# A change to a kernel

A Trainium2 kernel in raw Bass. Each change is traced through the code before it is run; then its result is given, and at the end why.

## The inputs

From the reference program:

~~~python
D_MODEL = 1024
BATCH = 1
SEQ = 256
DEPTH = 2
N_HEADS = 16
HEAD_DIM = 64
ATTN_DIM = N_HEADS * HEAD_DIM
ROT_DIM = HEAD_DIM // 4
ROPE_THETA = 500000.0
D_FF = 2816
FFN_RESIDUAL_WEIGHT = 0.5
N_A_LAYERS = DEPTH // 2
N_B_LAYERS = DEPTH - N_A_LAYERS
DILATION_PAIRS = ((128, 1), (512, 4), (2048, 16))
MOBA_BLOCK = 256
MOBA_TOPK = 3
MOBA_Q_CHUNK = 32
RMS_EPS = 1e-6
N_HEADS_2 = D_MODEL // HEAD_DIM
N_A = max(1, DEPTH // 2)
N_B = DEPTH - N_A
DECAY_LORA = 64
AAA_LORA = 64
MV_LORA = 32
GATE_LORA = 160
N_GROUPS = 4
EXP_PER_GROUP = 8
N_EXPERTS = N_GROUPS * EXP_PER_GROUP
TOP_K = 2
D_EXPERT = 512
EXPERT_BLOCK = 128
Q_BLOCK = 128
DEEPNORM_ALPHA = (2 * DEPTH) ** 0.25
DEEPNORM_BETA = (8 * DEPTH) ** -0.25
LN_EPS = 1e-5
GN_EPS = 64e-5
QK_EPS = 1e-6
_drawn_inputs = setup_inputs
def setup_inputs(seed=0):
    out = dict(first_inputs(seed))
    for name, value in second_inputs(seed + 1).items():
        if name != "x":
            out[name + "_2"] = value
    return out
def setup_inputs(seed=0):
    import zlib
    import numpy as np
    out = dict(_drawn_inputs(seed))
    spreads = {}
    factors = {'ffn1_norm': 2.936,
     'mix_norm': 4.013,
     'ffn2_norm': 3.53,
     'kv_norm': 5.969,
     'ada_b_2': 3.335,
     'rw_w1_2': 8.0,
     'rw_w2_2': 8.0,
     'rw_a0_2': 3.789,
     'rw_a1_2': 4.847,
     'rw_a2_2': 4.551,
     'rw_kk_2': 7.821,
     'rw_ka_2': 4.831,
     'rw_gn_g_2': 7.006,
     'rw_gn_b_2': 5.946,
     'kv_ada_w_2': 4.991,
     'kv_ada_b_2': 8.0,
     'kv_knorm_2': 8.0,
     'fx_qnorm_2': 8.0,
     'moe_bgrp_2': 5.873,
     'moe_bexp_2': 8.0}
    for name, (base, spread) in spreads.items():
        noise = np.random.default_rng([zlib.crc32(name.encode()), seed]).standard_normal(out[name].shape)
        drawn = base * np.exp(spread * noise) if base else spread * noise
        out[name] = __import__('jax').numpy.asarray(drawn.astype(out[name].dtype))
    for name, factor in factors.items():
        out[name] = (out[name] * factor).astype(out[name].dtype)
    return out
~~~

## The kernel

This version passes the check below. Parts that the changes do not touch are left out, as marked.

~~~python
from contextlib import ExitStack, contextmanager
import numpy as np
import concourse.bass as bass
from concourse import mybir
F32 = mybir.dt.float32
F32R = mybir.dt.float32r
I32 = mybir.dt.int32
U32 = mybir.dt.uint32
ALU = mybir.AluOpType
ACT = mybir.ActivationFunctionType
AX = mybir.AxisListType
P = 128
SEQ, D = 256, 1024
TB = SEQ // P
KC = D // P
H, HD = 16, 64
DFF = 2816
SLAB = 256
NSLAB = DFF // SLAB
# ... lines 20 to 23 left out
UNIT = 2048
BANK = 512
# ... lines 26 to 91 left out
class Cursor:
# ... lines 93 to 100 left out
    def take(self, dmas=1):
        return self._at(self.pos % R, dmas)
# ... lines 103 to 111 left out
        for _ in range(EXPERT_UNITS):
# ... lines 113 to 119 left out
        self.i = None
        self.pos += (n - 1) * per
        for x in range(span):
            self.lots[x] += (n - 1) * 16 * (per // span)
# ... lines 124 to 132 stand in the diff
    return 3 * s + 4 if s < NSLAB - 1 else 3 * s + 2
# ... lines 134 to 140 stand in the diff
    PROJ_AT[_name] = _b
    _b += _k
    for _ in range(_k):
        PROJ_DONE.append(_sums)
# ... lines 145 to 147 left out
TRANS = ["ffn0", "mix_a", "q_a", "k_a", "o_a", "ffn1", "kv", "ffn2", "mix_b", "k_b", "q_b", "o_b", "ffn3",
         "mix_r", "y_r", "moe0", "kv_f", "k_f", "q_f", "o_f", "moe1"]
SHIFTED = {"moe0": (0, "f0"), "kv_f": (1, "kv"), "mix_f": (1, "m1"), "moe1": (2, "f1")}
ROWS = ["final_norm", "sh_m0", "sc_m0", "w0", "a0", "k_k", "k_a", "r_k", "gn_g", "gn_b", "gt_m0", "ln_g0", "ln_b0",
        "gt_f0", "ln_g1", "ln_b1", "gt_m1", "ln_g2", "ln_b2", "gt_f1", "ln_g3", "ln_b3"]
NROW = 6
ROW_SLOT = [0, 1, 2, 3, 4, 5, 0, 1, 2, 3, 4, 5, 4, 5, 4, 0, 4, 5, 4, 5, 4, 0]
# ... lines 155 to 168 stand in the diff
def build(nc, A, out):
    ctx = ExitStack()
    with ctx:
        place = {}
# ... lines 173 to 176 left out
        def twin(name, shape):
            return nc.alloc_sbuf_tensor_at(name + "_r", shape, F32R, offset=place[name])
# ... lines 179 to 185 left out
        B = [sb(f"B{i}", [P, TB, D]) for i in range(10)]
        cols = sb("cols", [P, 2 * len(SHIFTED) + 7, KC])
        def cst(name, *shape):
            a, n = CONST_AT[name]
            v = const[:, a:a + n]
            if len(shape) == 2:
                v = v.rearrange("p (a b) -> p a b", a=shape[0])
            return v
# ... lines 194 to 196 left out
        def factor(name, k):
            return cols[:, 2 * list(SHIFTED).index(name), k:k + 1]
        def shift(name, k):
            return cols[:, 2 * list(SHIFTED).index(name) + 1, k:k + 1]
        ident = cst("ident")
        bank = [ctx.enter_context(nc.psum_tensor(f"bank{i}", [P, BANK], F32)) for i in range(8)]
        Xn = B[0]
        Q, K, V = B[1], B[2], B[3]
        QT = B[4][:].rearrange("p a (b c) -> p (a b) c", c=SEQ)
        KT = B[5][:].rearrange("p a (b c) -> p (a b) c", c=SEQ)
# ... lines 207 to 240 left out
        lo, mix_t = lo_mix[:, 0:D], lo_mix[:, D:2 * D]
        def tiny(i, n):
            return small_s[:, i:i + n]
# ... lines 244 to 246 left out
        rms_m, rms_r, rms_i = [[tiny(6 * i + 2 * j, 2) for i in range(2)] for j in range(3)]
        sq = tiny(92, 4).rearrange("p (h e) -> p h e", h=TB)
        at_neg = [tiny(16 + 2 * i, 2) for i in range(4)]
        at_sum = tiny(24, 2 * H).rearrange("p (t h) -> p t h", t=TB)
        at_inv = [tiny(i, 8).rearrange("p (t h) -> p t h", t=TB) for i in (56, 240)]
        rows = sb("rows", [P, NROW, D])
# ... lines 253 to 258 stand in the diff
        once = [B[7][:].rearrange("p a b -> p (a b)"), B[1][:].rearrange("p a b -> p (a b)"),
                nc.alloc_sbuf_tensor_at("B4_B5", [P, UNIT], F32, offset=place["B4"] + 4 * D)[:]]
        def panel(slot):
            return ring[:, slot, :] if slot < R else more[slot - R]
        def hi_gate(s):
            return Br[(1, 0)[s % 2]][:]
        def hi_up(s):
# ... lines 266 to 279 stand in the diff
        mod_w = [wkx[:, D * i:D * (i + 1)] for i in range(3)] + [B[8][:, 1, :]]
        gn_t = [mix_t[:, 0:BANK], mix_t[:, BANK:D]]
        mods = nc.dram_tensor("mod_rows", (len(MODS), MODW), F32, kind="Internal").ap()
        Yacc = B[1]
        XeT = [B[i][:].rearrange("p a (k s) -> p (a k) s", s=4 * CAP) for i in (2, 7)]
        m_h, m_sg = B[3][:, 0, 0:BANK], B[3][:, 0, BANK:2 * BANK]
# ... lines 286 to 308 left out
        ov_hT = m_hT, B[2][:, 0, 0:BANK]
        rt_idx = ctx.enter_context(nc.sbuf_tensor("rt_idx", [P, 16], U32))[:].rearrange("p (t n) -> p t n", t=TB)
        fQ, fK, fV, fG = B[1], B[2], B[3], B[0]
        fx = B[8]
        aug_f, aug_r = fx[:, 1, 0:SEQ], fx[:, 1, SEQ:2 * SEQ]
# ... lines 314 to 319 stand in the diff
            return aug_tiles[h % 2]
        tr_source = {"y_r": B[1], "k_f": fK, "q_f": fQ, "q_a": Q, "k_a": K, "k_b": B[5], "q_b": Q}
        for name in TRANS:
# ... lines 323 to 325 left out
        w_free = sem("w_free")
# ... lines 327 to 332 left out
        row_landed = [sem(f"row_landed{i}") for i in range(NROW)]
        row_free = [sem(f"row_free{i}") for i in range(NROW)]
# ... lines 335 to 351 left out
        tr_dve = sem("tr_dve")
        pj_pe = sem("pj_pe")
        pj_act = sem("pj_act")
        pj_dve = sem("pj_dve")
        sp_hi = sem("sp_hi")
        sp_lo = sem("sp_lo")
        xs_lo = sem("xs_lo")
# ... lines 359 to 426 left out
        fx_landed = sem("fx_landed")
        fx_z1 = sem("fx_z1")
        fx_act = sem("fx_act")
        fx_pe = sem("fx_pe")
# ... lines 431 to 433 left out
        col_set = sem("col_set")
        xm_act = sem("xm_act")
        xm_dve = sem("xm_dve")
# ... lines 437 to 473 left out
            def link(self, ins):
                self.n += 1
                ins.then_inc(self.s, 1)
                self.eng.wait_ge(self.s, self.n)
# ... lines 478 to 480 left out
        def wait_taken(eng, b):
            who, n = PROJ_TAKES[b]
            eng.wait_ge(pj_act if who == "act" else pj_dve, n)
        @block.sync
        def _(sp):
# ... lines 486 to 489 left out
            sp.dma_start(gains[:], A["gains"]).then_inc(in_landed, 16)
            def load(*parts):
                slot, _, pos = cur.take(len(parts))
                sp.wait_ge(w_free, pos)
                for c0, src in parts:
# ... lines 495 to 498 left out
                    sp.dma_start(dst, src).then_inc(w_landed[slot], 16)
            def panels(w):
                for x in range(w.shape[0]):
                    load((0, w[x]))
            def ffn(g, u, d):
                load((0, g[0]))
                load((0, u[0]))
                if cur.pos == 2:
                    sp.dma_start(cs, A["c"]).then_inc(const_landed, 16)
                    sp.dma_start(const[:, P:], A["const"][:, P:]).then_inc(const_landed, 16)
# ... lines 509 to 539 left out
            def moe(l):
# ... lines 541 to 545 left out
                def load_next(i, n):
                    slot, _, pos = cur.take_expert()
                    sp.wait_ge(w_free, pos - MORE)
# ... lines 549 to 552 left out
                def open_slot(t):
                    slot, _, _ = place_of[t]
                    i, n = divmod(opening[t], 12)
                    sp.dma_start(panel(slot), source(i, n)).then_inc(w_landed[slot], 16)
                def open_ring(t):
                    pos = place_of[t][2]
                    sp.wait_ge(w_free, pos if t < MORE_AT else pos - MORE)
# ... lines 560 to 571 left out
                else:
                    sp.wait_ge(at_o, H // 4 * 3)
# ... lines 574 to 578 left out
                if l:
                    sp.wait_ge(pj_pe, PROJ_DONE[PROJ_AT["wo_f"] + 1] + TB)
# ... lines 581 to 591 left out
                with overflowed(sp, l):
                    with sp.Fori(0, N_EXP) as i:
                        sp.wait_ge(ov_step[l], i + 1)
                        for j in range(3):
                            for half in range(2):
# ... lines 597 to 604 stand in the diff
        @block.tensor
        def _(pe):
            cur = Cursor()
            owed = [0]
            pe.sem_inc(w_free, R)
            def unit():
                slot, landed, _ = cur.take()
                pe.wait_ge(w_landed[slot], landed)
                return slot
            def mm(out, lhsT, rhs, start=True, stop=True, signal=None, transpose=False, tile=None):
                if transpose:
                    ins = pe.transpose(out, lhsT, rhs)
                else:
                    ins = pe.matmul(out, lhsT, rhs, start=start, stop=stop, skip_group_check=True)
                if signal is not None:
                    ins.then_inc(signal, 1)
                elif owed[0]:
                    ins.then_inc(w_free, owed[0])
                    owed[0] = 0
# ... lines 624 to 627 left out
            def mod_sums(r):
# ... lines 629 to 633 left out
                for j in range(MODW // BANK):
                    mm(bank[7][32 * j:32 * j + 1, :], cst("upto", TB, SEQ)[:, 0, SEQ - 1:SEQ], mod_acc[r % 2][:, j * BANK:(j + 1) * BANK],
                       signal=mod_pe if j == MODW // BANK - 1 else None)
            def transposes(name):
                n = TRANS_AT[name]
                src = tr_source[name]
# ... lines 640 to 646 left out
                if name == "ffn2":
                    wait_taken(pe, PROJ_AT["kv_b"] + 3)
                pe.wait_ge(tr_src, n + 1)
                for b in range(4):
# ... lines 651 to 654 left out
                    for k in (2 * b, 2 * b + 1):
                        for h in range(TB):
# ... lines 657 to 660 left out
                            mm(tr_bank(name, b)[:, c:c + P], x, ident, transpose=True,
                               signal=tr_pe if k % 2 and h else None)
# ... lines 663 to 667 left out
            def copied(name, c):
                pe.wait_ge(tr_act, 2 * TRANS_AT[name] + 1 + c)
                pe.wait_ge(tr_dve, 2 * TRANS_AT[name] + 1 + c)
            def project(name, lhs, halves=TB, of=None):
                first = PROJ_AT[name]
                for b in range(first, first + PROJ_N[name]):
                    if b >= 2:
                        wait_taken(pe, b - 2)
                    for u in range(2):
                        if of and b == first:
                            copied(of, u)
                        s = unit()
                        w = ring[:, s, :].rearrange("p (k n) -> p k n", k=4)
                        for h in range(halves):
                            for k in range(4):
                                kk = 4 * u + k
# ... lines 684 to 717 stand in the diff
                            for k in range(4):
# ... lines 719 to 725 stand in the diff
                return lambda k, h: buf[:, k, h * P:(h + 1) * P]
            def split(n, x, i):
                x += SPLIT_AT[f"ffn{n}"] + 1
                pe.wait_ge(sp_lo, x if i is None else i * 6 + x)
            def three(out, whi, wlo, xhi, xlo, start, stop, signal=None):
# ... lines 731 to 733 left out
            def first_gate(n, out, hi, w):
                t = slice(0, P)
                for k in range(KC):
                    if k % 4 == 0:
                        copied(f"ffn{n}", k // 4)
                    mm(out, hi[:, k, t], xt_r[:, k, :], k == 0, False)
# ... lines 740 to 746 stand in the diff
                wg, wu, hg, hu = [v.rearrange("p (k n) -> p k n", k=KC)
                                  for v in (ring_r[:, sg, :], ring_r[:, su, :], hi_gate(s), hi_up(s))]
                split(n, gate_unit(s), i)
                gate, up = (wg, hg, 0), (wu, hu, SEQ)
                order = [(0, gate), (1, gate), (0, up), (1, up)] if s == 0 else [(0, gate), (0, up), (1, gate), (1, up)]
                for c, (w, hi, o) in order:
# ... lines 753 to 757 left out
                    if s == 0 and c == 0 and w is wg:
                        first_gate(n, bank[4 + q % 4][:, 0:SEQ], hi, w)
                        if f"ffn{n}" in MODS:
                            pe.wait_ge(mod_take, MODS.index(f"ffn{n}") + 1)
# ... lines 762 to 770 left out
            def down(n, s, i=None):
                u = unit()
                w, hi = [v.rearrange("p (c n) -> p c n", c=2) for v in (ring_r[:, u, :], hi_down(s))]
                q0, last = 2 * (NSLAB * n + s), s == NSLAB - 1
                split(n, down_unit(s), i)
                def add(h, e, c, stop, signal):
                    q, t, d = (q0 + c) % 4, slice(h * P, (h + 1) * P), slice(e * BANK, (e + 1) * BANK)
                    o, first = bank[2 * h + e][:, :], s == 0 and c == 0
# ... lines 779 to 794 left out
            def ffn(n):
# ... lines 796 to 805 left out
            def attention(n, Q_, K_, V_, bias=False):
                g = H // 2 * n
                for i in range(H // 2 + 2):
                    if i < H // 2:
# ... lines 810 to 814 left out
                        for t in range(TB):
                            for par in range(2):
# ... lines 817 to 819 left out
                                mm(o, Q_[q, r, t * P:(t + 1) * P], K_[q, r, 0:n_s], True, not bias,
                                   signal=at_s if t and not bias else None)
# ... lines 822 to 1185 left out
            def s_u(c):
                def step(g):
# ... lines 1188 to 1190 left out
                    for side in range(2):
                        for x, r in rk_pairs(g):
                            for par in range(2):
                                q = slice(HD * par, HD * par + HD)
                                lhs = AR[q, r, 1, t] if side else w[q, x, t]
                                mm(rk_bank(g, par)[t, side * SEQ + x * HD:side * SEQ + (x + 1) * HD], lhs, Z[q, r, :],
                                   signal=rk_pe[g % 2] if par and side and x == 3 else None)
                return step
            def s_z(c):
                def step(g):
                    need(g, f"u_{c}")
                    t, (h, cols) = slice(CH * c, CH * c + CH), rk_cols(g)
                    for x in range(4):
                        for n in range(2):
                            for par in range(2):
# ... lines 1206 to 1208 left out
                                if n:
                                    mm(o, rK[t, h, hc], rV[t, h, hc], False, True,
                                       signal=rk_pe[g % 2] if x == 3 and par else None)
# ... lines 1212 to 1228 left out
            wait_taken(pe, PROJ_AT["qkv_a"] + 5)
# ... lines 1230 to 1264 left out
                rk_wait(pe, "dve", g, "yb")
            transposes("y_r")
            project("wo_r", tokens_of(xt), of="y_r")
            moe(0)
# ... lines 1269 to 1294 stand in the diff
            moe(1)
        @block.scalar
        def _(act):
            def shifted(name, dst, b, o):
                act.wait_ge(col_set, 1)
                for k in (2 * b, 2 * b + 1):
                    ins = act.activation(dst[:, k, :], o[:, (k % 2) * SEQ:(k % 2 + 1) * SEQ], ACT.Identity,
                                         bias=shift(name, k), scale=factor(name, k))
                return ins
            def transposes(name, dst, gain_name=None, scale=1.0):
                n = TRANS_AT[name]
                for b in (0, 2):
                    act.wait_ge(tr_pe, 4 * n + b + 1)
                    if name in SHIFTED:
                        ins = shifted(name, dst, b, bank[4 + b])
                    elif gain_name:
                        for k in (2 * b, 2 * b + 1):
                            ins = act.activation(dst[:, k, :], tr_bank(name, b)[:, (k % 2) * SEQ:(k % 2 + 1) * SEQ],
                                                 ACT.Copy, scale=gain(gain_name, k))
                    else:
                        ins = act.activation(dst[:, 2 * b:2 * b + 2, :], pair_of(bank[4 + b]), ACT.Copy, scale=scale)
                    ins.then_inc(tr_act, 1)
# ... lines 1317 to 1324 left out
            def square(h, e):
                c = slice(e * BANK, (e + 1) * BANK)
                act.activation(Xn[:, h, c], X[:, h, c], ACT.Square, accum_out=sq[:, h, e:e + 1]).then_inc(sq_set, 1)
            def squares(n):
                if n in (2, 5):
                    first = PROJ_AT["wo_a" if n == 2 else "wo_b"]
                    for j in range(2):
                        for h in range(TB):
                            act.wait_ge(pj_dve, PROJ_TAKES[first + j][1] - TB + h + 1)
# ... lines 1334 to 1340 left out
            def root(n):
                if 1 <= n <= len(NORMED):
# ... lines 1343 to 1345 left out
                    act.activation(m, sq[:, :, 1], ACT.Copy, scale=1.0 / D, bias=RMS_EPS).then_inc(sq_sum, 1)
# ... lines 1347 to 1353 left out
                if n < len(NORMED):
                    act.wait_ge(nm_inv, n + 1)
                    act.activation(Xn[:, 1, :], X[:, 1, :], ACT.Copy, scale=rms_i[n % 2][:, 1:2]).then_inc(nm_act, 1)
            def take(name, dst, blocks=None):
                first = PROJ_AT[name]
                for j in blocks or range(PROJ_N[name]):
                    for h in range(TB):
                        act.wait_ge(pj_pe, PROJ_DONE[first + j] + h + 1)
                        act.activation(dst(j, h), bank[2 * ((first + j) % 2) + h][:, :], ACT.Copy).then_inc(pj_act, 1)
            def columns(*bufs):
                return lambda j, h: bufs[j // 2][:, h, (j % 2) * BANK:(j % 2 + 1) * BANK]
# ... lines 1365 to 1368 left out
            def split(hi, back=None):
                slot, landed, pos = cur.take()
                act.wait_ge(w_landed[slot], landed)
                if back:
                    act.wait_ge(w_free, pos - back + R)
                act.activation(hi, ring[:, slot, :], ACT.Copy).then_inc(sp_hi, 1)
# ... lines 1375 to 1391 left out
            def take_split(name, dst):
                n = PROJ_N[name]
                for j in range(n):
                    if j == 0:
                        split(hi_proj(1), 2)
                    if j + 1 < n:
                        split(hi_proj(0), 2)
                    take(name, dst, blocks=(j,))
                    if j + 1 < n:
                        split(hi_proj(1), 2)
# ... lines 1402 to 1432 left out
            def split_out(first, hi_units=hi_proj):
                if first:
                    split(hi_units(0), 2)
                else:
                    for x in range(1, 4):
                        split(hi_units(x % 2), 2 if x > 1 else None)
# ... lines 1439 to 1575 left out
            act.activation(pct[:].rearrange("p k c -> p (k c)"), bank[4][:, 0:32], ACT.Exp).then_inc(rk_f, 1)
            act.wait_ge(rk_c, 2)
            act.wait_ge(xi_set, 6)
            for h in range(TB):
                for n, sc in enumerate((1.0, -1.0)):
                    for j in range(2):
                        act.activation(rE[n][:, h, j * BANK:(j + 1) * BANK], rk_sum(h, j), ACT.Exp,
                                       scale=sc).then_inc(rk_f, 1)
            for h in range(TB):
                act.wait_ge(rk_z, 4 + h)
                act.activation(rE[2][:, h, :], rE[2][:, h, :], ACT.Exp).then_inc(rk_f, 1)
# ... lines 1587 to 1621 left out
            act.activation(hs_root[:, H:2 * H], hs_sum[:, H:2 * H], ACT.Sqrt).then_inc(gn_root, 1)
            transposes("y_r", xt)
            root(7)
# ... lines 1625 to 1660 stand in the diff
            root(9)
            moe(1)
            root(10)
        @block.vector
        def _(dve):
# ... lines 1666 to 1677 left out
            def layer_norm(n, tag, Y_, proj=None, trans=None):
                st = statistics()
                mv = tiny(88, 4).rearrange("p (h s) -> p h s", h=TB)
                if proj:
                    gt = row("gt_" + tag)
                    for j in range(2):
                        c = slice(j * BANK, (j + 1) * BANK)
                        for h in range(TB):
                            b = PROJ_AT[proj] + j
                            dve.wait_ge(pj_pe, PROJ_DONE[b] + h + 1)
                            dve.scalar_tensor_tensor(out=Y_[:, h, c], in0=gt[:, c], scalar=1.0,
                                                     in1=bank[2 * (b % 2) + h][:, :], op0=ALU.add, op1=ALU.mult)\
                                .then_inc(pj_dve, 1)
                            dve.wait_ge(pj_dve, PROJ_TAKES[b][1] - TB + h + 1)
# ... lines 1692 to 1715 left out
            def norm_gain(n):
                g = row(f"ln_g{n}")
                for h in range(TB):
                    ins = dve.tensor_tensor(X[:, h, :], X[:, h, :], g, ALU.mult)
                row_done(ins, f"ln_g{n}")
            def norm_bias(n):
                b = row(f"ln_b{n}")
                for h in range(TB):
                    ins = dve.tensor_tensor(X[:, h, :], X[:, h, :], b, ALU.add)
                row_done(ins, f"ln_b{n}")
            def squares(h, e):
# ... lines 1727 to 1729 left out
            def mean_square(n):
# ... lines 1731 to 1735 left out
                dve.tensor_scalar(rms_m[n % 2], rms_m[n % 2], 1.0 / D, RMS_EPS, ALU.mult, ALU.add).then_inc(rms_ms, 1)
# ... lines 1737 to 1742 left out
            def shifted(name, dst, b, o):
                dve.wait_ge(col_set, 1)
                for k in (2 * b, 2 * b + 1):
                    ins = dve.tensor_scalar(dst[:, k, :], o[:, (k % 2) * SEQ:(k % 2 + 1) * SEQ], factor(name, k),
                                            shift(name, k), ALU.mult, ALU.add)
                return ins
            def transposes(name, dst, gain_name=None, scale=None):
                n = TRANS_AT[name]
                for b in (1, 3):
                    dve.wait_ge(tr_pe, 4 * n + b + 1)
                    if name in SHIFTED:
                        ins = shifted(name, dst, b, bank[4 + b])
                    elif gain_name:
                        for k in (2 * b, 2 * b + 1):
                            ins = dve.tensor_scalar(dst[:, k, :], tr_bank(name, b)[:, (k % 2) * SEQ:(k % 2 + 1) * SEQ],
                                                    gain(gain_name, k), None, ALU.mult)
                    elif scale:
                        ins = dve.tensor_scalar(dst[:, 2 * b:2 * b + 2, :], pair_of(bank[4 + b]), scale, None, ALU.mult)
                    else:
                        ins = dve.tensor_copy(dst[:, 2 * b:2 * b + 2, :], pair_of(bank[4 + b]))
                    ins.then_inc(tr_dve, 1)
# ... lines 1764 to 1767 left out
            def split(n, x, hi, i=None):
                slot, _, _ = cur.take()
                x += SPLIT_AT[n if isinstance(n, str) else f"ffn{n}"] + 1
                dve.wait_ge(sp_hi, x if i is None else i * 6 + x)
                dve.tensor_tensor(ring_r[:, slot, :], ring[:, slot, :], f32(hi), ALU.subtract).then_inc(sp_lo, 1)
            def split_around(n, hi, between):
                slot, _, _ = cur.take()
                dve.wait_ge(sp_hi, SPLIT_AT[n] + 1)
# ... lines 1776 to 1778 left out
                dve.tensor_tensor(ring_r[:, slot, b], ring[:, slot, b], f32(hi[:, b]), ALU.subtract).then_inc(sp_lo, 1)
            def split_units(name, hi_units):
                for x in range(1, PROJ_N[name] * 2):
                    split(name, x, hi_units(x % 2))
            def operand_lo(name, g=None):
                dve.wait_ge(tr_act, 2 * TRANS_AT[name] + 2)
                dve.wait_ge(tr_dve, 2 * TRANS_AT[name] + 2)
                for k in range(KC):
                    ins = dve.scalar_tensor_tensor(out=x_lo(k), in0=tr_bank(name, k // 2)[:, k % 2 * SEQ:(k % 2 + 1) * SEQ],
# ... lines 1788 to 1806 stand in the diff
                t = ff_silu_t[n % 2]
                dve.wait_ge(ff_silu, v(n + 1))
                dve.tensor_tensor(t, t, bank[4 + n % 4][:, SEQ:2 * SEQ], ALU.mult).then_inc(ff_m, 1)
# ... lines 1810 to 1812 left out
                dve.tensor_tensor(ff_lo_t[n % 4], t, f32(ff_h_t[n % 4]), ALU.subtract).then_inc(ff_h, 1)
# ... lines 1814 to 1840 left out
            def ffn(n):
# ... lines 1842 to 1857 left out
            def add_projection(name):
                first = PROJ_AT[name]
                for j in range(2):
                    for h in range(TB):
                        dve.wait_ge(pj_pe, PROJ_DONE[first + j] + h + 1)
                        x = X[:, h, j * BANK:(j + 1) * BANK]
                        dve.tensor_tensor(x, bank[2 * ((first + j) % 2) + h][:, :], x, ALU.add).then_inc(pj_dve, 1)
# ... lines 1865 to 1881 left out
            def attention(n, mask, bias=False):
# ... lines 1883 to 1923 left out
                dve.engine_nop().then_inc(tr_src, 1)
            def split_out(name, first, hi_units=hi_proj):
                for x in ((0,) if first else (1, 2, 3)):
                    split(name, x, hi_units(x % 2))
            def heads(buf, h):
                return buf[:, h, :].rearrange("p (h d) -> p h d", d=HD)
            def head_sums(src, h):
# ... lines 1931 to 1949 stand in the diff
                ins.then_inc(tr_src, 1)
            def hot(e0):
                return dve.tensor_tensor(m_hot.rearrange("p t (e s) -> p t e s", s=CAP),
                                         cst("slots").unsqueeze(1).unsqueeze(1).to_broadcast([P, TB, 4, CAP]),
# ... lines 1954 to 2004 left out
            def moe(l):
# ... lines 2006 to 2014 left out
                def packed(xe, c, o, v):
                    dve.wait_ge(mo_x, v)
                    shifted(f"moe{l}", xe, c, o).then_inc(mo_xd, 1)
# ... lines 2018 to 2315 left out
            def low(b):
                return b[:, 0:SEQ].rearrange("p (x s) -> p x s", s=CH)
# ... lines 2318 to 2409 left out
            dve.tensor_scalar(hs_sum[:, hs], hs_sum[:, hs], 1.0 / HD, GN_EPS, ALU.mult, ALU.add).then_inc(gn_var, 1)
# ... lines 2411 to 2417 left out
            dve.engine_nop().then_inc(tr_src, 1)
            transposes("y_r", xt)
            layer_norm(0, "m0", B[1], proj="wo_r", trans="moe0")
# ... lines 2421 to 2476 stand in the diff
            split_out("wo_f", False, hi_out)
            layer_norm(2, "m1", B[1], proj="wo_f", trans="moe1")
            moe(1)
            layer_norm(3, "f1", Yacc)
        @block.gpsimd
        def _(pool):
# ... lines 2483 to 2499 left out
            def group_norms():
# ... lines 2501 to 2508 left out
                for i in (gn_g, gn_b):
                    pool.wait_ge(row_landed[i % NROW], 16 * (i // NROW + 1))
# ... lines 2511 to 2540 left out
                pool.sem_inc(row_free[gn_g % NROW], 1)
                pool.sem_inc(row_free[gn_b % NROW], 1)
# ... lines 2543 to 2648 left out
    def columns(v):
        return np.asarray(v).reshape(KC, P).T
# ... lines 2651 to 2660 left out
~~~

## The check

Each version is built for the chip and then run in the instruction-level simulator with its race detector on. The run must end, and the outputs must be finite and agree with the reference within bounds. A version can fail by a data race, a semaphore race, a deadlock, NaN or inf, wrong values, a read of memory that it has not written, or a refusal by the build. The simulator fills memory that was never written with NaN and refuses most reads of bytes that still belong to an earlier tile.

## Change 1, to the kernel above

~~~diff
--- before.py
+++ after.py
@@ -124,9 +124,10 @@
 def f32(ap):
     return ap.bitcast(F32)
 SPLIT = [("ffn0", 3 * NSLAB), ("qkv_a", 12), ("wo_a", 4), ("ffn1", 3 * NSLAB), ("kv_b", 8), ("ffn2", 3 * NSLAB),
-         ("q_b", 4), ("wo_b", 4), ("ffn3", 3 * NSLAB), ("kv_f", 8), ("qg_f", 8), ("wo_f", 4)]
+         ("q_b", 4), ("wo_b", 4), ("ffn3", 3 * NSLAB), ("wk_f", 4), ("wq_f", 4), ("wg_f", 4), ("wv_f", 4),
+         ("wo_f", 4)]
 SPLIT_AT = {n: sum(k for _, k in SPLIT[:i]) for i, (n, _) in enumerate(SPLIT)}
-SPLIT_NO = {n: i for i, (n, _) in enumerate(SPLIT)}
+LOW_NO = {n: i for i, (n, _) in enumerate(x for x in SPLIT if x[0] not in ("wg_f", "wv_f"))}
 def gate_unit(s):
     return 3 * s - 1 if s else 0
 def down_unit(s):
@@ -134,7 +135,8 @@
 PROJ = [("qkv_a", 6, "act"), ("wo_a", 2, "dve"), ("kv_b", 4, "act"), ("q_b", 2, "act"), ("wo_b", 2, "dve"),
         ("lora_w", 2, "dve"), ("lora_a", 2, "dve"),
         ("rwkv_k", 2, "act"), ("rwkv_r", 2, "act"), ("rwkv_v", 2, "act"),
-        ("wo_r", 2, "dve"), ("kv_f", 4, "act"), ("forget", 1, "dve"), ("qg_f", 4, "act"), ("wo_f", 2, "dve")]
+        ("wo_r", 2, "dve"), ("wk_f", 2, "act"), ("forget", 1, "dve"), ("wq_f", 2, "act"), ("wg_f", 2, "act"),
+        ("wv_f", 2, "act"), ("wo_f", 2, "dve")]
 PROJ_AT, PROJ_TAKES, PROJ_DONE, _b = {}, [], [], 0
 _taken, _sums = {"act": 0, "dve": 0}, 0
 for _name, _k, _eng in PROJ:
@@ -155,14 +157,14 @@
 ROW_TURN = [ROW_SLOT[:i].count(x) for i, x in enumerate(ROW_SLOT)]
 PAIRS = N_EXP // 2
 EXPERT_UNITS = 12 * PAIRS - len(ONCE)
-MOE_AT = [SPLIT_AT["kv_f"] + 20, SPLIT_AT["kv_f"] + 20 + EXPERT_UNITS + 20]
+MOE_AT = [SPLIT_AT["wk_f"] + 20, SPLIT_AT["wk_f"] + 20 + EXPERT_UNITS + 20]
 PROJ_N = {n: k for n, k, _ in PROJ}
 TRANS_AT = {n: i for i, n in enumerate(TRANS)}
 MODS = ["mix_a", "q_a", "kv", "ffn2", "mix_b", "ffn3", "mix_r"]
 MODW = 2048
 MOD_STEPS = MODW // D * KC
 NORMED = ["ffn0", "mix_a", "ffn1", "kv", "mix_b", "ffn3"]
-COPIED = {"qkv_a": "mix_a", "wo_a": "o_a", "kv_b": "kv", "q_b": "mix_b", "wo_b": "o_b", "kv_f": "kv_f", "wo_f": "o_f"}
+COPIED = {"qkv_a": "mix_a", "wo_a": "o_a", "kv_b": "kv", "q_b": "mix_b", "wo_b": "o_b", "wk_f": "kv_f", "wo_f": "o_f"}
 FILLED = {"mix_a": 3, "kv": 3, "mix_b": 3, "mix_r": 6, "ffn1": 4, "ffn3": 4}
 MOD_ROWS = {n: D * i for i, n in enumerate(["sh_m0", "sc_m0", "gt_m0", "sh_f0", "sc_f0", "gt_f0", "sh_kv", "sc_kv",
                                             "sh_m1", "sc_m1", "gt_m1", "sh_f1", "sc_f1", "gt_f1"])}
@@ -253,6 +255,7 @@
         bc = [rows[:, i, :] for i in range(NROW)]
         Br = {i: twin(f"B{i}", [P, UNIT]) for i in range(10)}
         ring_r, xt_r = twin("ring", [P, R, UNIT]), twin("xt", [P, KC, SEQ])
+        rows_r = twin("rows", [P, NROW * D])
         lo_r, wkx_r = twin("lo_mix", [P, UNIT]), twin("wks", [P, 2 * UNIT])
         more = [rows[:, 0:2, :].rearrange("p a b -> p (a b)"), B[8][:].rearrange("p a b -> p (a b)"),
                 rows[:, 2:4, :].rearrange("p a b -> p (a b)"), lo_mix[:], wks[:, 0:UNIT], wks[:, UNIT:2 * UNIT]]
@@ -266,14 +269,18 @@
             return Br[(2, 4)[s % 2]][:]
         def hi_down(s):
             return Br[6][:] if s < NSLAB - 1 else hi_up(s + 1)
-        xm_r = Br[5][:].rearrange("p (k t) -> p k t", k=KC)
+        xm_r = wkx_r[:, 0:UNIT].rearrange("p (k t) -> p k t", k=KC)
         def hi_proj(u):
             return Br[(6, 4)[u]][:]
+        def hi_fox(u):
+            return Br[(6, 9)[u]][:]
         def hi_out(u):
-            return Br[(6, 2)[u]][:]
+            return Br[(2, 6)[u]][:]
         def x_lo(k):
             t, k0 = (lo_r, 0) if k < 4 else (Br[7][:, 2 * SEQ:4 * SEQ], 4) if k < 6 else (wkx_r[:, 3 * D:3 * D + 2 * SEQ], 6)
             return t[:, (k - k0) * SEQ:(k - k0 + 1) * SEQ]
+        def xm_lo(k):
+            return rows_r[:, D + k * SEQ:D + (k + 1) * SEQ]
         ff_h_t = [Br[7][:, D + SEQ * i:D + SEQ * (i + 1)] for i in range(4)]
         ff_lo_t = [Br[8][:, SEQ * i:SEQ * (i + 1)] for i in range(4)]
         mod_acc = [B[9][:].rearrange("p a b -> p (a b)"), rows[:, 4:6, :].rearrange("p a b -> p (a b)")]
@@ -314,6 +321,7 @@
         aug_tiles = [fx[:, 1, 512 + SEQ * i:512 + SEQ * (i + 1)] for i in range(2)]
         fx_ls = fx[:, 0, 512:736].rearrange("p (t n) -> p t n", t=TB)
         fx_w = fx[:, 0, 736:864].rearrange("p (k n) -> p k n", k=KC)
+        fx_wr = Br[8][:, 0:2 * H * KC].rearrange("p (k n) -> p k n", k=KC)
         fx_b, fx_kn, fx_qn = fx[:, 0, 864:880], fx[:, 0, 880:944], fx[:, 0, 944:1008]
         fx_z = [small[:, 32 * i:32 * (i + 1)].rearrange("p (t n) -> p t n", t=TB) for i in range(4)]
         def aug_l(h):
@@ -597,8 +605,9 @@
                                 sp.dma_start(ring[:, 2 * j + half, :], w[j][i, :, half]).then_inc(ov_landed[l], 16)
                     sp.wait_ge(ov_step[l], N_EXP + 1)
             moe(0)
-            panels(A["kv_2"])
+            panels(A["kv_2"][0:4])
             panels(A["fx_wqg_2"])
+            panels(A["kv_2"][4:8])
             panels(A["fx_wo_2"])
             moe(1)
             finish()
@@ -684,34 +693,32 @@
                                 mm(bank[2 * (b % 2) + h][:, :], lhs(kk, h), w[:, k, :], kk == 0, kk == KC - 1,
                                    signal=None if k < 3 or (u == 0 and h < halves - 1) else pj_pe if u else w_free)
                     owed[0] += 1
-            def project_split(name, hi_units=hi_proj):
+            def project_split(name, hi_units=hi_proj, blocks=None):
                 first = PROJ_AT[name]
-                x_hi = xm_r if name == "qg_f" else xt_r
-                for b in range(first, first + PROJ_N[name]):
+                x_hi, low = (xm_r, xm_lo) if name in ("wq_f", "wg_f") else (xt_r, x_lo)
+                for b in [first + j for j in blocks or range(PROJ_N[name])]:
                     if b >= 2:
                         wait_taken(pe, b - 2)
                     for u in range(2):
                         s = unit()
                         pe.wait_ge(sp_lo, SPLIT_AT[name] + 2 * (b - first) + u + 1)
                         hi, w = [v.rearrange("p (k n) -> p k n", k=4) for v in (hi_units(u), ring_r[:, s, :])]
-                        if b == first and u == 0:
+                        if b == first and name in LOW_NO:
                             if name in COPIED:
-                                copied(COPIED[name], 0)
+                                copied(COPIED[name], u)
                             for h in range(TB):
                                 t = slice(h * P, (h + 1) * P)
                                 for k in range(4):
-                                    o = bank[2 * (b % 2) + h][:, :]
-                                    mm(o, x_hi[:, k, t], hi[:, k, :], k == 0, False)
-                                    mm(o, x_hi[:, k, t], w[:, k, :], False, False)
-                            pe.wait_ge(xs_lo, 2 * SPLIT_NO[name] + 1)
+                                    kk, o = 4 * u + k, bank[2 * (b % 2) + h][:, :]
+                                    mm(o, x_hi[:, kk, t], hi[:, k, :], kk == 0, False)
+                                    mm(o, x_hi[:, kk, t], w[:, k, :], False, False)
+                            pe.wait_ge(xs_lo, 2 * LOW_NO[name] + u + 1)
                             for h in range(TB):
                                 t = slice(h * P, (h + 1) * P)
                                 for k in range(4):
-                                    mm(bank[2 * (b % 2) + h][:, :], x_lo(k)[:, t], hi[:, k, :], False, False,
-                                       signal=w_free if h and k == 3 else None)
-                            pe.wait_ge(xs_lo, 2 * SPLIT_NO[name] + 2)
-                            if name in COPIED:
-                                copied(COPIED[name], 1)
+                                    kk, o = 4 * u + k, bank[2 * (b % 2) + h][:, :]
+                                    mm(o, low(kk)[:, t], hi[:, k, :], False, kk == KC - 1,
+                                       signal=None if k < 3 or (u == 0 and h == 0) else pj_pe if u else w_free)
                             continue
                         for h in range(TB):
                             t = slice(h * P, (h + 1) * P)
@@ -719,7 +726,7 @@
                                 kk, o = 4 * u + k, bank[2 * (b % 2) + h][:, :]
                                 mm(o, x_hi[:, kk, t], hi[:, k, :], kk == 0, False)
                                 mm(o, x_hi[:, kk, t], w[:, k, :], False, False)
-                                mm(o, x_lo(kk)[:, t], hi[:, k, :], False, kk == KC - 1,
+                                mm(o, low(kk)[:, t], hi[:, k, :], False, kk == KC - 1,
                                    signal=None if k < 3 or (u == 0 and h == 0) else pj_pe if u else w_free)
                     owed[0] += 1
             def tokens_of(buf):
@@ -740,7 +747,7 @@
                     mm(out, w[:, k, t], xt_r[:, k, :], False, False)
                 for k in range(KC):
                     if k % 4 == 0:
-                        pe.wait_ge(xs_lo, 2 * SPLIT_NO[f"ffn{n}"] + k // 4 + 1)
+                        pe.wait_ge(xs_lo, 2 * LOW_NO[f"ffn{n}"] + k // 4 + 1)
                     mm(out, hi[:, k, t], x_lo(k), False, k == KC - 1)
             def gate_up(n, s, i=None):
                 sg, su = unit(), unit()
@@ -1269,26 +1276,30 @@
             stay_busy(0, 6)
             pe.wait_ge(mo_acc, 4 * PAIRS)
             transposes("kv_f")
-            project_split("kv_f")
+            project_split("wk_f", hi_fox)
             b = PROJ_AT["forget"]
             wait_taken(pe, b - 2)
-            pe.wait_ge(fx_landed, 64)
+            pe.wait_ge(fx_z1, 1)
             for h in range(TB):
+                o = bank[2 * (b % 2) + h]
                 for k in range(KC):
                     t = slice(h * P, (h + 1) * P)
-                    mm(bank[2 * (b % 2) + h][:, 0:H], f32(xt_r[:, k, t]), fx_w[:, k, :], k == 0, False)
-                    mm(bank[2 * (b % 2) + h][:, 0:H], f32(x_lo(k)[:, t]), fx_w[:, k, :], False, k == KC - 1,
+                    mm(o[:, 0:2 * H], xt_r[:, k, t], fx_wr[:, k, :], k == 0, False)
+                    mm(o[:, 0:H], x_lo(k)[:, t], fx_wr[:, k, 0:H], False, k == KC - 1,
                        signal=pj_pe if k == KC - 1 else None)
             pe.wait_ge(xm_act, 1)
             pe.wait_ge(xm_dve, 1)
-            project_split("qg_f")
+            project_split("wq_f", hi_fox)
+            pe.wait_ge(fx_z1, 3)
+            mm(bank[7][0:112, 0:SEQ], fx_ls[:, 0, :], cst("upto", TB, SEQ)[:, 0, :], True, False)
+            mm(bank[7][0:112, 0:SEQ], fx_ls[:, 1, :], cst("upto", TB, SEQ)[:, 1, :], False, True, signal=fx_pe)
+            project_split("wg_f", hi_fox, blocks=(0,))
+            pe.wait_ge(fx_z1, 4)
             transposes("k_f")
-            pe.wait_ge(fx_z1, 2)
-            wait_taken(pe, PROJ_AT["qg_f"] + 3)
-            mm(bank[2][0:112, 0:SEQ], fx_ls[:, 0, :], cst("upto", TB, SEQ)[:, 0, :], True, False)
-            mm(bank[2][0:112, 0:SEQ], fx_ls[:, 1, :], cst("upto", TB, SEQ)[:, 1, :], False, True, signal=fx_pe)
-            pe.wait_ge(fx_z1, 3)
+            project_split("wg_f", hi_fox, blocks=(1,))
             transposes("q_f")
+            project_split("wv_f", hi_fox)
+            wait_taken(pe, PROJ_AT["wv_f"] + 1)
             attention(2, QT, KT, fV, bias=True)
             transposes("o_f")
             project_split("wo_f", hi_out)
@@ -1625,36 +1636,52 @@
             moe(0)
             root(8)
             cur.skip_second_trunk()
-            split(hi_proj(0))
+            def head_square(src, name, scratch):
+                act.wait_ge(pj_act, PROJ_TAKES[PROJ_AT[name] + 1][1])
+                act.activation(scratch[:], src[:], ACT.Square).then_inc(fx_act, 1)
+            split(hi_fox(0))
             transposes("kv_f", xt_r)
-            take_split("kv_f", columns(fK, fV))
+            split(hi_fox(1))
+            shifted("mix_f", xm_r, 0, bank[4])
+            shifted("mix_f", xm_r, 1, bank[5]).then_inc(xm_act, 1)
+            split(hi_fox(0), 2)
+            take("wk_f", columns(fK), blocks=(0,))
+            split(hi_fox(1), 2)
+            split(hi_fox(0), 2)
+            take("wk_f", columns(fK), blocks=(1,))
+            head_square(fK, "wk_f", fV)
+            split(hi_fox(1), 2)
+            split(hi_fox(0), 2)
+            take("wq_f", columns(fQ), blocks=(0,))
             act.wait_ge(rk_z, 6)
             act.activation(hs_root, hs_sum, ACT.Sqrt).then_inc(rk_f, 1)
-            split(hi_proj(0), 2)
-            shifted("mix_f", xm_r, 0, bank[4])
-            shifted("mix_f", xm_r, 1, bank[5]).then_inc(xm_act, 1)
-            split(hi_proj(1), 2)
-            act.wait_ge(fx_z1, 1)
+            split(hi_fox(1), 2)
+            act.wait_ge(fx_z1, 2)
             act.activation(fx_z[1], fx_z[1], ACT.Exp, scale=-1.0).then_inc(fx_act, 1)
-            act.wait_ge(fx_act, 1)
+            act.wait_ge(fx_act, 2)
             act.activation(fx_z[1], fx_z[1], ACT.Ln, bias=1.0).then_inc(fx_act, 1)
-            split(hi_proj(0), 2)
-            take("qg_f", columns(fQ), blocks=(0,))
-            split(hi_proj(1), 2)
-            split(hi_proj(0), 2)
-            take("qg_f", columns(fQ), blocks=(1,))
-            split(hi_proj(1), 2)
+            split(hi_fox(0), 2)
+            take("wq_f", columns(fQ), blocks=(1,))
+            head_square(fQ, "wq_f", fV)
+            split(hi_fox(1), 2)
+            split(hi_fox(0), 2)
+            take("wg_f", columns(fG), blocks=(0,))
             act.wait_ge(rk_z, 7)
             act.activation(hs_root, hs_sum, ACT.Sqrt).then_inc(rk_f, 1)
-            split(hi_proj(0), 2)
-            take("qg_f", columns(fQ, fG), blocks=(2,))
-            split(hi_proj(1), 2)
-            take("qg_f", columns(fQ, fG), blocks=(3,))
-            act.wait_ge(pj_act, PROJ_TAKES[PROJ_AT["qg_f"] + 3][1])
+            transposes("k_f", KT)
+            split(hi_fox(1), 2)
+            split(hi_fox(0), 2)
+            take("wg_f", columns(fG), blocks=(1,))
+            transposes("q_f", QT, scale=-HD ** -0.5)
+            split(hi_fox(1), 2)
+            act.wait_ge(pj_act, PROJ_TAKES[PROJ_AT["wg_f"] + 1][1])
             act.activation(fG[:], fG[:], ACT.Sigmoid).then_inc(fx_act, 1)
-            transposes("k_f", KT)
-            transposes("q_f", QT, scale=-HD ** -0.5)
-            split_out(True, hi_out)
+            split(hi_fox(0), 2)
+            take("wv_f", columns(fV), blocks=(0,))
+            split(hi_fox(1), 2)
+            split(hi_out(0))
+            act.activation(tiny(250, 1), ident[:, 0:1], ACT.Exp)
+            take("wv_f", columns(fV), blocks=(1,))
             attention(2)
             transposes("o_f", xt_r)
             split_out(False, hi_out)
@@ -1788,19 +1815,18 @@
                                                    scalar=gain(g, k) if g else 1.0, in1=f32(xt_r[:, k, :]), op0=ALU.mult, op1=ALU.subtract)
                     if k % 4 == 3:
                         ins.then_inc(xs_lo, 1)
-            def shifted_lo(name, split_name, hi):
-                for k0 in (0, 4):
-                    dve.wait_ge(xs_lo, 2 * SPLIT_NO[split_name] + k0 // 4)
-                    for k in range(k0, k0 + 4):
-                        o = bank[4 + k // 2][:, k % 2 * SEQ:(k % 2 + 1) * SEQ]
-                        t = mix_t[:, (k - k0) * SEQ:(k - k0 + 1) * SEQ]
-                        ins = dve.scalar_tensor_tensor(out=t, in0=o, scalar=factor(name, k),
-                                                       in1=f32(hi[:, k, :]), op0=ALU.mult, op1=ALU.subtract)
-                    link(ins)
-                    for k in range(k0, k0 + 4):
-                        t = mix_t[:, (k - k0) * SEQ:(k - k0 + 1) * SEQ]
-                        ins = dve.tensor_scalar(x_lo(k), t, shift(name, k), None, ALU.add)
-                    ins.then_inc(xs_lo, 1)
+            def shifted_lo(name, split_name, hi, low, k0):
+                dve.wait_ge(xs_lo, 2 * LOW_NO[split_name] + k0 // 4)
+                for k in range(k0, k0 + 4):
+                    o = bank[4 + k // 2][:, k % 2 * SEQ:(k % 2 + 1) * SEQ]
+                    t = mix_t[:, (k - k0) * SEQ:(k - k0 + 1) * SEQ]
+                    ins = dve.scalar_tensor_tensor(out=t, in0=o, scalar=factor(name, k),
+                                                   in1=f32(hi[:, k, :]), op0=ALU.mult, op1=ALU.subtract)
+                link(ins)
+                for k in range(k0, k0 + 4):
+                    t = mix_t[:, (k - k0) * SEQ:(k - k0 + 1) * SEQ]
+                    ins = dve.tensor_scalar(low(k), t, shift(name, k), None, ALU.add)
+                ins.then_inc(xs_lo, 1)
             def hidden(n, i):
                 def v(c):
                     return c if i is None else i * 4 + c
@@ -1931,19 +1957,18 @@
                 return dve.tensor_reduce(hs_sum[:, h * H:(h + 1) * H], heads(src, h), AX.X, ALU.add)
             def per_head(t, h):
                 return t[:, h * H:(h + 1) * H].unsqueeze(2).to_broadcast([P, H, HD])
-            def head_squares(buf):
-                for h in range(TB):
-                    ins = dve.tensor_tensor(B[9][:, h, :], buf[:, h, :], buf[:, h, :], ALU.mult)
-                link(ins)
-                head_sums(B[9], 0)
-                link(head_sums(B[9], 1))
+            def head_means(squares, n):
+                dve.wait_ge(fx_act, n)
+                head_sums(squares, 0)
+                link(head_sums(squares, 1))
                 dve.tensor_scalar(hs_sum, hs_sum, 1.0 / HD, QK_EPS, ALU.mult, ALU.add).then_inc(rk_z, 1)
-            def head_norm(buf, g, n):
+            def head_scale(buf, n):
                 dve.wait_ge(rk_f, n)
                 link(dve.reciprocal(hs_inv, hs_root))
                 for h in range(TB):
                     ins = dve.tensor_tensor(heads(buf, h), heads(buf, h), per_head(hs_inv, h), ALU.mult)
                 link(ins)
+            def head_gain(buf, g):
                 for h in range(TB):
                     ins = dve.tensor_tensor(heads(buf, h), heads(buf, h),
                                             g.unsqueeze(1).to_broadcast([P, H, HD]), ALU.mult)
@@ -2421,56 +2446,72 @@
             moe(0)
             layer_norm(1, "f0", Yacc, trans="kv_f")
             cur.skip_second_trunk()
-            split("kv_f", 0, hi_proj(0))
+            split("wk_f", 0, hi_fox(0))
             transposes("kv_f", xt_r)
             dve.wait_ge(tr_act, 2 * TRANS_AT["kv_f"] + 2)
             dve.wait_ge(tr_dve, 2 * TRANS_AT["kv_f"] + 2)
-            shifted_lo("kv_f", "kv_f", xt_r)
-            split_units("kv_f", hi_proj)
-            norm_gain(1)
-            norm_bias(1)
+            shifted_lo("kv_f", "wk_f", xt_r, x_lo, 0)
+            split("wk_f", 1, hi_fox(1))
+            shifted_lo("kv_f", "wk_f", xt_r, x_lo, 4)
+            split("wk_f", 2, hi_fox(0))
             shifted("mix_f", xm_r, 2, bank[6])
             shifted("mix_f", xm_r, 3, bank[7]).then_inc(xm_dve, 1)
-            wait_taken(dve, PROJ_AT["kv_f"] + 1)
             dve.wait_ge(fx_landed, 64)
-            head_squares(fK)
-            split("qg_f", 0, hi_proj(0))
-            head_norm(fK, fx_kn, 15)
-            split("qg_f", 1, hi_proj(1))
+            link(dve.tensor_copy(fx_wr[:, :, 0:H], fx_w))
+            dve.tensor_tensor(fx_wr[:, :, H:2 * H], fx_w, f32(fx_wr[:, :, 0:H]), ALU.subtract).then_inc(fx_z1, 1)
+            split("wk_f", 3, hi_fox(1))
+            dve.wait_ge(xm_act, 1)
+            dve.wait_ge(xm_dve, 1)
+            shifted_lo("mix_f", "wq_f", xm_r, xm_lo, 0)
+            split("wq_f", 0, hi_fox(0))
+            shifted_lo("mix_f", "wq_f", xm_r, xm_lo, 4)
+            split("wq_f", 1, hi_fox(1))
+            head_means(fV, 1)
             b = PROJ_AT["forget"]
             for h in range(TB):
+                o = bank[2 * (b % 2) + h]
                 dve.wait_ge(pj_pe, PROJ_DONE[b] + h + 1)
-                dve.tensor_tensor(fx_z[0][:, h, :], bank[2 * (b % 2) + h][:, 0:H], fx_b, ALU.add).then_inc(pj_dve, 1)
+                dve.tensor_tensor(fx_z[0][:, h, :], o[:, 0:H], fx_b, ALU.add)
+            link(dve.engine_nop())
+            for h in range(TB):
+                o = bank[2 * (b % 2) + h]
+                dve.tensor_tensor(fx_z[0][:, h, :], o[:, H:2 * H], fx_z[0][:, h, :], ALU.add).then_inc(pj_dve, 1)
             wait_taken(dve, b)
             link(dve.tensor_scalar(fx_z[1], fx_z[0], -1.0, None, ALU.mult))
             dve.tensor_tensor(fx_z[1], fx_z[0], fx_z[1], ALU.max).then_inc(fx_z1, 1)
-            dve.wait_ge(xm_act, 1)
-            dve.wait_ge(xm_dve, 1)
-            shifted_lo("mix_f", "qg_f", xm_r)
+            split("wq_f", 2, hi_fox(0))
+            head_scale(fK, 15)
+            split("wq_f", 3, hi_fox(1))
             link(dve.memset(fx_ls, 0.0))
-            dve.wait_ge(fx_act, 2)
+            dve.wait_ge(fx_act, 3)
             for x in range(4):
-                n = 16 if x == 3 else 32
                 ins = dve.scalar_tensor_tensor(out=fx_ls[:, :, 32 * x:32 * x + 16], in0=fx_z[0], scalar=0.0, in1=fx_z[1],
                                                op0=ALU.min, op1=ALU.subtract)
             ins.then_inc(fx_z1, 1)
-            for x in range(2, 6):
-                split("qg_f", x, hi_proj(x % 2))
-            wait_taken(dve, PROJ_AT["qg_f"] + 1)
-            head_squares(fQ)
-            for x in range(6, 8):
-                split("qg_f", x, hi_proj(x % 2))
-            head_norm(fQ, fx_qn, 16)
-            transposes("k_f", KT)
+            head_gain(fK, fx_kn)
+            split("wg_f", 0, hi_fox(0))
             dve.wait_ge(fx_pe, 1)
-            f = bank[2][0:112, 0:SEQ]
+            f = bank[7][0:112, 0:SEQ]
             dve.tensor_scalar(aug_f[0:112], f, cst("aug_val")[0:112], cst("aug_one")[0:112], ALU.mult, ALU.add)
             link(dve.tensor_scalar(aug_r[0:112], f, cst("aug_one")[0:112], -1.0, ALU.mult, ALU.mult))
             dve.tensor_scalar(aug_r[0:112], aug_r[0:112], cst("aug_val")[0:112], None, ALU.add).then_inc(fx_z1, 1)
+            split("wg_f", 1, hi_fox(1))
+            head_means(fV, 4)
+            split("wg_f", 2, hi_fox(0))
+            transposes("k_f", KT)
+            head_scale(fQ, 16)
+            split("wg_f", 3, hi_fox(1))
+            head_gain(fQ, fx_qn)
+            split("wv_f", 0, hi_fox(0))
             transposes("q_f", QT, scale=-HD ** -0.5)
+            norm_gain(1)
+            split("wv_f", 1, hi_fox(1))
+            norm_bias(1)
+            split("wv_f", 2, hi_fox(0))
+            split("wv_f", 3, hi_fox(1))
             split_out("wo_f", True, hi_out)
-            dve.wait_ge(fx_z1, 3)
-            dve.wait_ge(fx_act, 3)
+            dve.wait_ge(fx_z1, 4)
+            dve.wait_ge(fx_act, 5)
             attention(2, cst("mask_causal", TB, SEQ), bias=True)
             transposes("o_f", xt_r)
             operand_lo("o_f")
~~~

### Trace

1. Hunks in order.
 - Tables: `SPLIT`, `PROJ` and `COPIED` break kv_f/qg_f into wk_f, wq_f, wg_f, wv_f. `LOW_NO` omits wg_f and wv_f.
 - Buffers: `rows_r` twin; `xm_r` moves to wks 0:2048; `hi_fox` = B6/B9; `hi_out` = B2/B6; `xm_lo` = rows 1024:3072; `fx_wr` = B8 0:256.
 - SP: panels in the order K, QG, V, O.
 - PE: `project_split` gains `blocks` and a new first block; the forget product goes F32R; the cumulative sum moves to bank 7.
 - ACT: squares into fV, `mix_f` hoisted, takes reordered.
 - DVE: `shifted_lo` halved, `head_means`/`head_scale`/`head_gain`, `norm_gain(1)` and `norm_bias(1)` later.

2. Do the tables keep the totals? wk, wq, wg, wv and wo have 4 units each, 20 in all, which is what the last `+ 20` of `MOE_AT[1]` assumes. Blocks before wo_f are 2+1+2+2+2 = 9, against 4+1+4 before, so bank parity is kept. `LOW_NO` gives wk_f 9, wq_f 10, wo_f 11. `xs_lo` therefore reaches 19/20, 21/22 and 23/24, as two increments per name produce. SP sends kv_2[0:4], then the eight QG panels, then kv_2[4:8]. The old `columns(fK, fV)` put blocks 0 and 1 (panels 0 to 3) in fK, so the slices match.

3. First block of `project_split`. With u=0, `w_free` is signalled at h=1, k=3; with u=1, `pj_pe` is signalled once per h. After it, `continue` skips only the generic inner loop, and `owed[0] += 1` still runs once per block. Start is `kk == 0` per h and stop is `kk == KC - 1`. For wq_f, `copied` is skipped, but PE has waited `xm_act` and `xm_dve`. `low` is chosen as `xm_lo` for wq_f and wg_f, and `x_lo` for wv_f. No printed instruction rewrites xt_r or `x_lo` before `transposes("o_f")`.

4. New places.
 - `xm_r` covers wks 0:2048 and `x_lo(6..7)` begins at 3072, so they are disjoint.
 - `xm_lo` covers row slots 1 and 2. From gt_m0 on, `ROW_SLOT` uses only 4, 5 and 0, so no row DMA lands there; ln_b1 sits in slot 0.
 - Those slots and wks are expert panels in moe(0). ACT and DVE write them only after waiting on `tr_pe` for kv_f, whose transposes follow moe(0) in PE order. The skill's TensorE page has matmuls complete in program order.
 - `fx_wr` ends at 256, before fx_ls at 512. Its writer waits `fx_landed` 64. Lines for other uses of B8 0:512 are left out.

5. Could the shorter scratch ordering race? `head_square(fK)` writes fV and raises fx_act to 1; DVE waits 1, sums it and raises rk_z to 6. ACT waits rk_z 6 before `head_square(fQ)` rewrites fV. DVE waits fx_act 4 and raises rk_z to 7, which ACT waits before taking wv_f into fV. Exp gives 2, Ln 3, Sigmoid 5; the waits 2, 3 and 5 agree. DVE overwrites fK only after rk_f 15, posted after the square on ACT's FIFO.

6. fx_z1 runs 1 (`fx_wr`), 2 (absolute value), 3 (`fx_ls`), 4 (aug). PE waits 1, 3, 4; ACT waits 2; attention waits 4. Bank 7: PE writes it after xs_lo 22, hence after DVE's last mix_f read. It rewrites bank 7 for k_f only after fx_z1 4, hence after aug was read.

7. Forget product. Columns 0:32 start at k=0; `x_lo` adds to 0:16 only. The sum of columns 0:16 and 16:32 is x_hi·(w_hi+w_lo)+x_lo·w_hi. DVE adds the bias first, puts `link(dve.engine_nop())` between, then adds columns 16:32 to fx_z[0]. Each instruction has one PSUM input. The nop reaches the engine, and its increment follows the earlier adds in DVE's FIFO. `pj_dve` rises twice, as `PROJ_TAKES` expects.

8. Deadlock run.
 - The wq unit 1 split waits for wk unit 3's release, which the forget's first unsignalled matmul carries. That needs only fx_z1 1 and the take of wk block 0, both earlier on their queues.
 - The wg unit 1 split needs wq unit 3, released by the first bank 7 matmul after fx_z1 3. DVE reaches 3 using rk_f 15 and fx_act 3, which ACT posted earlier.
 - Wg unit 3 needs wg unit 1, released by the first k_f transpose. That needs `tr_src` from `head_gain(fK)` and fx_z1 4; DVE has both before `split("wg_f", 2)`.
 - Wv unit 1 needs the q_f transposes, whose source `head_gain(fQ)` waits on rk_f 16.
 - Wv unit 3 is released for by wv block 1's first matmul. No cycle appears.

9. `hi_out(0)` is now B2, which is fK. ACT writes it after `transposes("q_f")` has waited a tr_pe value past all of k_f, so PE's reads of fK are over. Whether attention's hidden tiles touch B2 is in left-out lines. B6 is rewritten only after attention.

10. PSUM banks 4 and 5. ACT issues `shifted("mix_f", xm_r, 0, bank[4])` right after `split(hi_fox(1))`, while DVE's `shifted_lo("kv_f", "wk_f", xt_r, x_lo, 0)` reads the same banks. The old wait on rk_z 6 that stood before it has moved. No semaphore orders these two readers. Both are reads, so no value depends on their order. The skill's PSUM page nevertheless says that simultaneous reads of one bank by ScalarE and VectorE collide on the chip. By time, ACT first copies 2048 elements (about 1.9 µs). DVE's four reads of 256 columns need about 1.6 µs after the same tr_act step if DVE's own transposes are finished. An overlap is possible but not certain.

11. Norm rows. `norm_gain(1)` changes X after the kv_f transposes were read, and before layer_norm(2). The row queue's lines are left out.

12. Weighing. Counts, scratch reuse and releases close. The riskiest new access is ACT's early read of banks 4 and 5, unordered against DVE's reads. PE's rewrite of bank 7 is closed by `pe.wait_ge(fx_z1, 4)`, and PE's later use of the banks follows xm_act and xs_lo. As two reads, usually separated by the split, they are expected not to be reported. The forecast is a pass, with a bank conflict as the main alternative.

Verdict before the run: it passes the check (chance of passing: 62 in 100).

### Result

The version failed with a data race.

~~~text
PsumBankConflict: PSUM bank conflict (core 0): Activation READ(bank5) and the earlier DVE READ(bank5) both use PSUM bank 5, partitions 0-31, and nothing orders them: the earlier instruction is DVE instruction #1423 and engine Activation is only synchronized with DVE instructions through #1420.
Prior Instruction I-14791 : DVE TensorScalarPtr out=[dt.float32r@xt_r_60_set+768:[[2048, 128], [1, 256]]] in=[dt.float32@bank5_set+256:[[512, 128], [1, 256]], dt.float32@cols_set+19:[[120, 128], [1, 1]], dt.float32@cols_set+27:[[120, 128], [1, 1]]] op0=AluOpType.mult reverse0=False op1=AluOpType.add reverse1=False apply_transpose=False is_tensor_scalar_addr=False is_scalar_tensor_tensor=False is_tensor_tensor_scan=False negate_second_output=False  update:S[tr_dve]++1
Current Instruction I-11697 : ACT Activation wait:S[col_set]>=1 out=[dt.float32r@wks_r_63_set+512:[[4096, 128], [1, 256]]] in=[dt.float32@bank5_set:[[512, 128], [1, 256]], dt.float32@cols_set+42:[[120, 128], [1, 1]], dt.float32@cols_set+34:[[120, 128], [1, 1]], 0] func=ActivationFunctionType.Identity 
~~~

## Trying a fix

Step 10 names the ACT side, but the reported DVE partner is a different one. `Activation READ(bank5)` is the first half of `shifted("mix_f", xm_r, 1, bank[5])`. The earlier DVE read, #1423, writes `xt_r` and raises `tr_dve`; it is the second half of bank 5 in DVE's `transposes("kv_f", xt_r)`. ACT is synchronized only through #1420. The change moved ACT's two calls ahead of its wait for `rk_z` 6, and `tr_pe` orders neither reader against the other. A wait for `tr_dve` alone would leave `shifted_lo("kv_f", "wk_f", xt_r, x_lo, 0)`, which reads banks 4 and 5 next. ACT must wait for that call's increment, `xs_lo` 2 * 9 + 1 = 19. It follows a `link` behind those reads, and so covers the `tr_dve` reads as well. DVE's later reads of banks 4 and 5 already wait for `xm_act`.

~~~diff
--- before.py
+++ after.py
@@ -1643,4 +1643,5 @@
             transposes("kv_f", xt_r)
             split(hi_fox(1))
+            act.wait_ge(xs_lo, 2 * LOW_NO["wk_f"] + 1)
             shifted("mix_f", xm_r, 0, bank[4])
             shifted("mix_f", xm_r, 1, bank[5]).then_inc(xm_act, 1)
~~~

With `xs_lo` 19 every earlier DVE read of banks 4 and 5 precedes ACT's. DVE reaches 19 on the first `sp_hi` of wk_f and both `tr_act` increments, all posted by ACT beforehand, so no cycle arises. The increment to 20 follows DVE's own wait for 19. The added wait changes no count or space. The remaining risk is a second fault hidden so far, in the row queue behind the later `norm_gain(1)` or in left-out uses of B8, B9 and the row slots. Chance of passing: 77 in 100.

The patched version passed the check.

The run confirms that waiting for `xs_lo` 19 closes the reported race and that no other fault shows in the check; the patched version was not run on a chip. The patch cures the fault. ACT's mix_f reads stay ahead of `rk_z` 6 but no longer overlap DVE's first `shifted_lo` half. The wait also covers that half's `tensor_scalar` adds, which read no PSUM.

## Why change 1 failed

The PSUM page gives the rule: accesses of two engines to one bank and quadrant must be ordered, reads included. Before the change `act.wait_ge(rk_z, 6)` supplied that order, because DVE posted 6 in `head_squares(fK)`, after its kv_f reads. A chip is exposed too: that page measured ScalarE and VectorE reads that overlap raising `PSUM_COLLISION`, mostly with wrong data. Whether these overlap on a chip was not run.

The trace in hindsight. Step 10 reached the right place and the moved `rk_z` wait, and even noted the chip's collision rule. Yet it reasoned "Both are reads, so no value depends on their order", and step 12 expected the pair "not to be reported". The first contradicts the PSUM page it cited, where colliding readers mostly get wrong data; the second is refuted by the result, where this bank conflict counts as a data race. Once "No semaphore orders these two readers" was written, the step should have ended in a finding.

Step 12's clause "usually separated by the split" rests on timing, which orders nothing.

Step 10 also compared ACT's reads only with DVE's `shifted_lo`. It mentioned DVE's own transposes only as a condition of its timing estimate, and did not check whether the bank 5 read in `transposes("kv_f", xt_r)` was ordered before ACT's. That ACT waits there for `tr_pe` and never for `tr_dve` is visible in the printed code.

To carry over. When PSUM reads are hoisted above a semaphore wait, check which other engine's accesses to those banks that wait ordered; an unordered ScalarE read beside a VectorE read of one bank and quadrant is a conflict even though neither writes.
